# A change to a kernel

A Trainium2 kernel in Tile. Each change is traced through the code before it is run; then its result is given, and at the end why.

## The inputs

From the reference program:

~~~python
D_MODEL = 2048
BATCH = 1
SEQ = 256
DEPTH = 1
HEAD_DIM = 128
N_ATTN_HEADS = 8
ATTN_WIDTH = N_ATTN_HEADS * HEAD_DIM
CONV_CHANNELS = D_MODEL - ATTN_WIDTH
CONV_GROUPS = 8
MIX_WIDTH = ATTN_WIDTH + CONV_CHANNELS
IN_COLS = 3 * ATTN_WIDTH + 2 * CONV_CHANNELS
MOBA_BLOCK = 256
MOBA_TOPK = 3
Q_CHUNK = 64
CONV_WIDTH = 31
D_FF = 4 * D_MODEL
RMS_EPS = 1e-6
LN_EPS = 1e-5
kernel_name = 'hybrid_moba_conformer_layer'
_drawn_inputs = setup_inputs
def setup_inputs(seed: int = 0) -> dict:
    key = jax.random.key(seed)
    ks = jax.random.split(key, 14)
    f32 = jnp.float32
    def nrm(k, shape, scale):
        return jax.random.normal(k, shape, f32) * scale
    def gain(k, shape):
        return 1.0 + 0.02 * jax.random.normal(k, shape, f32)
    return {
        'x': nrm(ks[0], (BATCH, SEQ, D_MODEL), 1.0),
        'g_mix_pre': gain(ks[1], (DEPTH, D_MODEL)),
        'w_in': nrm(ks[2], (DEPTH, D_MODEL, IN_COLS), D_MODEL ** -0.5),
        'b_glu': nrm(ks[3], (DEPTH, 2 * CONV_CHANNELS), 0.02),
        'w_dw': nrm(ks[4], (DEPTH, CONV_WIDTH, CONV_CHANNELS), CONV_WIDTH ** -0.5),
        'b_dw': nrm(ks[5], (DEPTH, CONV_CHANNELS), 0.02),
        'ln_conv_g': gain(ks[6], (DEPTH, CONV_CHANNELS)),
        'ln_conv_b': nrm(ks[7], (DEPTH, CONV_CHANNELS), 0.02),
        'w_out': nrm(ks[8], (DEPTH, MIX_WIDTH, D_MODEL), MIX_WIDTH ** -0.5),
        'g_mix_post': gain(ks[9], (DEPTH, D_MODEL)),
        'g_ffn_pre': gain(ks[10], (DEPTH, D_MODEL)),
        'w_ff1': nrm(ks[11], (DEPTH, D_MODEL, D_FF), D_MODEL ** -0.5),
        'w_ff2': nrm(ks[12], (DEPTH, D_FF, D_MODEL), D_FF ** -0.5),
        'g_ffn_post': gain(ks[13], (DEPTH, D_MODEL)),
    }
def setup_inputs(seed=0):
    import zlib
    import numpy as np
    out = dict(_drawn_inputs(seed))
    spreads = {}
    factors = {'g_mix_pre': 3.007,
     'b_glu': 3.7,
     'ln_conv_g': 12.554,
     'ln_conv_b': 13.633,
     'g_mix_post': 3.733,
     'g_ffn_pre': 13.565,
     'g_ffn_post': 17.232,
     'b_dw': 5.899}
    for name, (base, spread) in spreads.items():
        noise = np.random.default_rng([zlib.crc32(name.encode()), seed]).standard_normal(out[name].shape)
        drawn = base * np.exp(spread * noise) if base else spread * noise
        out[name] = __import__('jax').numpy.asarray(drawn.astype(out[name].dtype))
    for name, factor in factors.items():
        out[name] = (out[name] * factor).astype(out[name].dtype)
    return out
~~~

## The kernel

This version passes the check below. Lines that stand in the diff are not repeated here, as marked.

~~~python
from collections import deque
from contextlib import ExitStack
import concourse.bass as bass
import concourse.tile as tile
from concourse import mybir
from concourse.masks import make_identity
from concourse._compat import with_exitstack
F32 = mybir.dt.float32
F32R = mybir.dt.float32r
BF16 = mybir.dt.bfloat16
AF = mybir.ActivationFunctionType
ALU = mybir.AluOpType
AX = mybir.AxisListType
P = 128
S = 256
NT = S // P
D = 2048
KD = D // P
AW = 1024
NH = 8
HD = 128
CC = 1024
GC = CC // P
CW = 31
PAD = CW - 1
FF = 8192
G = 512
CH = 1024
RMS_EPS = 1e-6
LN_EPS = 1e-5
MASKED = -1e36
@with_exitstack
def tile_hybrid_layer(
# ... lines 34 to 57 stand in the diff
    stat = ctx.enter_context(tc.tile_pool(name="stat", bufs=2))
    pmain = ctx.enter_context(tc.tile_pool(name="pmain", bufs=2, space=bass.MemoryType.PSUM))
    paux = ctx.enter_context(tc.tile_pool(name="paux", bufs=4, space=bass.MemoryType.PSUM))
    def aux(name):
        return paux.tile([P, G], F32, tag="aux", name=name)
    def acc():
        return pmain.tile([P, 2, G], F32, tag="mm", name="mm")
    due = {}
    filler = deque()
    clock = [0]
    rate = [4]
    def later(n, fn, *args):
        due.setdefault(clock[0] + n, deque()).append((fn, args))
    def tick():
        clock[0] += 1
        for fn, args in due.pop(clock[0], ()):
            fn(*args)
# ... lines 75 to 87 stand in the diff
        eng = nc.vector
        if pool_lo[0] and clock[0] % pool_lo[0] == 0:
            eng = nc.gpsimd
        eng.tensor_sub(lo[:, :n], raw[:, :n], hi[:, :n].bitcast(F32))
        return view(hi), view(lo)
    def mm_rows(ps, a, ak, t, wh, wl, nk, first, last):
# ... lines 94 to 123 stand in the diff
                o = ps[:, b, :].rearrange("p (h s) -> p h s", h=2)
                cs = slice(b * P, (b + 1) * P)
                st, en = first and j == 0, last and j == nk - 1
                low = lambda: nc.tensor.matmul(o[:, 0, tok], wl[:, j, cs], a[:, ak + j, 0, tok],
                                               start=False, stop=False)
                if en:
                    low()
# ... lines 131 to 158 stand in the diff
        nc.scalar.activation(tb, ps[:, :, S:], AF.Copy)
        z = pool.tile([P, 2, S], F32, tag="z", name="z", bufs=2)
        nc.vector.tensor_add(z, ps[:, :, :S], tb)
        return z
    def over(a, n):
        return a[:, None, :].to_broadcast([P, n, S])
    def rsqrt_row(ss, prev4, name):
        v4 = stat.tile([P, 1], F32, name=f"v4_{name}")
        nc.vector.tensor_scalar(v4, ss, 4.0 / D, prev4, op0=ALU.mult, op1=ALU.add)
        y = stat.tile([P, 1], F32, name=f"y_{name}")
        nc.scalar.activation(y, ss, AF.Sqrt, scale=4.0 / D, bias=prev4)
        nc.vector.reciprocal(y, y)
        t = stat.tile([P, 1], F32, name=f"t_{name}")
        nc.vector.tensor_scalar(t, v4, y, y, op0=ALU.mult, op1=ALU.mult)
        yn = stat.tile([P, 1], F32, name=f"yn_{name}")
        nc.vector.tensor_scalar_mul(yn, y, -1.0)
        r = stat.tile([P, 1], F32, name=f"r_{name}")
        nc.vector.tensor_scalar(r, t, -3.0, yn, op0=ALU.add, op1=ALU.mult)
        return r
    def sums_before(cols, n, name):
        s = stat.tile([P, 1], F32, name=f"sb_{name}")
        nc.vector.reduce_sum(s, cols[:, :n], axis=AX.X)
        p4 = stat.tile([P, 1], F32, name=f"p4_{name}")
        nc.vector.tensor_scalar(p4, s, 4.0 / D, 4.0 * RMS_EPS, op0=ALU.mult, op1=ALU.add)
        return p4
    def square_sum(dst, src):
        junk = stat.tile([P, G], BF16, name="junk", bufs=1)
        nc.scalar.activation(junk[:, :src.shape[-1]], src, AF.Square, accum_out=dst)
    def token_rows(rs, dst):
        p = aux("prow")
# ... lines 189 to 291 stand in the diff
                filler.append(tap(g + b, k) if k else first(g + b))
    def gate_out(ps, g, sig):
        z = merged(ph1, ps)
        nc.gpsimd.tensor_mul(z, z, over(Rx, 2))
        for b in range(2):
            nc.scalar.activation(sig[:, b, :], z[:, b, :], AF.Sigmoid, bias=col("bglu", GC + g + b))
    def value_out(ps, g, sig):
        z = merged(ph1, ps)
        nc.gpsimd.tensor_mul(z, z, over(Rx, 2))
        for b in range(2):
            nc.vector.scalar_tensor_tensor(hpad[:, g + b, PAD:], z[:, b, :], col("bglu", g + b),
                                           sig[:, b, :], op0=ALU.add, op1=ALU.mult)
# ... lines 304 to 321 stand in the diff
        nc.gpsimd.tensor_mul(tt, z, over(R, 2))
        return tt
    def scores(pair, qT, kT, pT):
        sc = ph1.tile([P, 2, 3 * P], F32, tag="sc", name="sc", bufs=2)
        mx = stat.tile([P, 2, 2], F32, name="mx")
        sm = stat.tile([P, 2, 2], F32, name="sm")
        for h in range(2):
            p = aux("psc")
            nc.tensor.matmul(p[:, :P], qT[:, h, :P], kT[:, h, :P], start=True, stop=True)
            nc.tensor.matmul(p[:, P:3 * P], qT[:, h, P:], kT[:, h, :], start=True, stop=True)
            slope = 2.0 ** (-8.0 * (2 * pair + h + 1) / NH)
            nc.vector.scalar_tensor_tensor(sc[:, h, :], dist, slope, p[:, :3 * P],
                                           op0=ALU.mult, op1=ALU.add)
        nc.vector.reduce_max(mx[:, :, 0], sc[:, :, :P], axis=AX.X)
        nc.vector.reduce_max(mx[:, :, 1], sc[:, :, P:], axis=AX.X)
        nc.vector.tensor_scalar_mul(mx, mx, -1.0)
        parts = [(h, t, sc[:, h, :P] if t == 0 else sc[:, h, P:]) for h in range(2) for t in range(NT)]
        for h, t, s in parts:
            nc.scalar.activation(s, s, AF.Exp, bias=mx[:, h, t:t + 1], accum_out=sm[:, h, t:t + 1])
# ... lines 341 to 347 stand in the diff
            for j in range(3):
                nc.tensor.transpose(p[:, j * P:(j + 1) * P], sc[:, h, j * P:(j + 1) * P], ident)
            nc.scalar.activation(pT[:, h, :], p[:, :3 * P], AF.Copy)
    def split(dst, kb, n, src):
        hi = dst[:, kb:kb + n, 0, :]
        nc.scalar.activation(hi, src, AF.Copy)
        nc.vector.tensor_sub(dst[:, kb:kb + n, 1, :], src, hi.bitcast(F32))
    def values(half, pTs, v):
        for b in range(2):
            p = aux("pav").rearrange("p (j s) -> p j s", j=2)
            for j in range(2):
                h = 2 * b + j
                hs = slice(h * HD, (h + 1) * HD)
# ... lines 361 to 398 stand in the diff
        tn = lnt("tn")
        nc.vector.tensor_mul(tn, rs, rs)
        nc.vector.tensor_mul(tn, tn, v1)
        nc.vector.tensor_scalar(tn, tn, -0.5, 1.5, op0=ALU.mult, op1=ALU.add)
        nc.vector.tensor_mul(rs, rs, tn)
        nc.vector.tensor_mul(y, y, over(rs, GC))
        for g in range(GC):
            last = nc.scalar.activation(ysq[:, g, :], y[:, g, :], AF.Silu,
# ... lines 407 to 432 stand in the diff
            square_sum(ssq[t][:, c:c + 1], pc[:, t, :])
            nc.gpsimd.tensor_mul(pc[:, t, :], pc[:, t, :], gbc_mix[:, c * G:(c + 1) * G])
    part.append(mg)
    p4m = [None] * NT
# ... lines 437 to 457 stand in the diff
            square_sum(ss[:, c:c + 1], xs[:, t, c * G:(c + 1) * G])
        tot = stat.tile([P, 1], F32, name="toth")
# ... lines 460 to 472 stand in the diff
    KQ = QF // P
    ssf = [stat.tile([P, 4], F32, name=f"ssf{t}") for t in range(NT)]
    p4f = [None] * NT
    def relu_squared(ps, ua, kb):
        z = merged(ph2, ps)
        t = ph2.tile([P, 2, S], F32, name="rl", bufs=2)
        nc.vector.scalar_tensor_tensor(t, z, 0.0, over(Rf, 2), op0=ALU.max, op1=ALU.mult)
# ... lines 480 to 492 stand in the diff
    gbc_ffn = ph2.tile([P, D], F32, name="gbc_ffn")
    nc.gpsimd.dma_start(gbc_ffn, g_ffn_post.to_broadcast([P, D]))
# ... lines 495 to 501 stand in the diff
        for c in range(4):
            cs = slice(c * G, (c + 1) * G)
            nc.vector.scalar_tensor_tensor(fp[:, t, cs], fp[:, t, cs], r, xs[:, t, cs],
                                           op0=ALU.mult, op1=ALU.add)
            nc.sync.dma_start(out2[t * P:(t + 1) * P, cs], fp[:, t, cs])
    def before_out():
        for t in range(NT):
            p4f[t] = sums_before(ssf[t], 3, f"f{t}")
    for q in range(NQ):
# ... lines 511 to 528 stand in the diff
            nc.vector.tensor_add(fc, ps, fc)
            if end:
                for t in range(NT):
# ... lines 532 to 541 stand in the diff
    import concourse.tile as _tile
    from concourse import mybir as _mybir
# ... lines 544 to 551 stand in the diff
    args.append(nc.dram_tensor("out_0_dram", (1, S, D), F32, kind="ExternalOutput").ap())
    with _tile.TileContext(nc) as tc:
        tile_hybrid_layer(tc, *args)
    r = _run(nc, [arrays], core_ids=[0])
    return r.results[0]["out_0_dram"]
~~~

## The check

Each version is built for the chip and then run in the instruction-level simulator with its race detector on. The run must end, and the outputs must be finite and agree with the reference within bounds. A version can fail by a data race, a semaphore race, a deadlock, NaN or inf, wrong values, a read of memory that it has not written, or a refusal by the build. The simulator fills memory that was never written with NaN and refuses most reads of bytes that still belong to an earlier tile. Tile gives a tile its slot at its first write; tiles of one tag take their slots in the order in which the code first writes them, while other ready work may be reordered; a deadlock over slots is found when the kernel is built.

## Change 1, to the kernel above

~~~diff
--- before.py
+++ after.py
@@ -34,24 +34,15 @@
     ctx: ExitStack,
     tc: tile.TileContext,
     x: bass.AP,
-    g_mix_pre: bass.AP,
-    w_in: bass.AP,
-    b_glu: bass.AP,
-    w_dw: bass.AP,
-    b_dw: bass.AP,
-    ln_conv_g: bass.AP,
-    ln_conv_b: bass.AP,
-    w_out: bass.AP,
+    xt: bass.AP,
+    vecs: bass.AP,
+    weights: bass.AP,
     g_mix_post: bass.AP,
-    g_ffn_pre: bass.AP,
-    w_ff1: bass.AP,
-    w_ff2: bass.AP,
     g_ffn_post: bass.AP,
     out: bass.AP,
 ):
     nc = tc.nc
     x2, out2 = x[0], out[0]
-    w_in, w_out, w_ff1, w_ff2 = w_in[0], w_out[0], w_ff1[0], w_ff2[0]
     const = ctx.enter_context(tc.tile_pool(name="const", bufs=1))
     wpool = ctx.enter_context(tc.tile_pool(name="wpool", bufs=1))
     apool = ctx.enter_context(tc.tile_pool(name="apool", bufs=1))
@@ -75,13 +66,15 @@
         for _ in range(min(rate[0], len(filler))):
             filler.popleft()()
     pool_lo = [0]
-    def load_w(w, k0, nk, c0, width):
+    words = [0]
+    def load_w(nk, width):
         n = nk * width
+        chunk, at = divmod(words[0], CH)
+        words[0] += n
         def view(t):
             return t[:, :n].rearrange("p (k c) -> p k c", k=nk)
         raw = wpool.tile([P, CH], F32, tag="raw", name="raw", bufs=RAW_BUFS)
-        nc.sync.dma_start(
-            view(raw), w[k0 * P:(k0 + nk) * P, c0:c0 + width].rearrange("(k p) c -> p k c", p=P))
+        nc.sync.dma_start(raw[:, :n], weights[chunk, :, at:at + n])
         hi = wpool.tile([P, CH], F32R, tag="whi", name="whi", bufs=SPLIT_BUFS)
         lo = wpool.tile([P, CH], F32R, tag="wlo", name="wlo", bufs=SPLIT_BUFS)
         nc.scalar.activation(hi[:, :n], raw[:, :n], AF.Copy)
@@ -94,30 +87,33 @@
         tok = slice(t * P, (t + 1) * P)
         for j in range(nk):
             h, l = a[:, ak + j, 0, tok], a[:, ak + j, 1, tok]
-            nc.tensor.matmul(ps[:, t, :], h, wh[:, j, :], start=first and j == 0, stop=False)
-            nc.tensor.matmul(ps[:, t, :], h, wl[:, j, :], start=False, stop=False)
-            nc.tensor.matmul(ps[:, t, :], l, wh[:, j, :], start=False, stop=last and j == nk - 1)
-    def group_rows(w, wk0, c0, a, ak0, nk, stagger=0, parts=None, on_first=None):
+            nc.tensor.matmul(ps, h, wh[:, j, :], start=first and j == 0, stop=False)
+            nc.tensor.matmul(ps, h, wl[:, j, :], start=False, stop=False)
+            nc.tensor.matmul(ps, l, wh[:, j, :], start=False, stop=last and j == nk - 1)
+    def group_rows(a, ak0, nk, stagger=0, on_first=None, during=()):
         ps = acc()
-        parts = parts or [(wk0, ak0, nk)]
-        chunks = [(wk + k, ak + k) for wk, ak, n in parts for k in range(0, n, 2)]
+        pt = [ps[:, t, :] for t in range(NT)]
+        if stagger:
+            pt[1] = acc()[:, 1, :]
         held = []
-        for c, (wk, ak) in enumerate(chunks):
-            wh, wl = load_w(w, wk, 2, c0, G)
-            first, last = c == 0, c == len(chunks) - 1
-            mm_rows(ps, a, ak, 0, wh, wl, 2, first, last)
-            if c >= len(chunks) - stagger:
-                held.append((ak, wh, wl, first, last))
+        for k in range(0, nk, 2):
+            wh, wl = load_w(2, G)
+            first, last = k == 0, k == nk - 2
+            mm_rows(pt[0], a, ak0 + k, 0, wh, wl, 2, first, last)
+            if k >= nk - 2 * stagger:
+                held.append((ak0 + k, wh, wl, first, last))
             else:
-                mm_rows(ps, a, ak, 1, wh, wl, 2, first, last)
+                mm_rows(pt[1], a, ak0 + k, 1, wh, wl, 2, first, last)
             if not (last and held):
                 tick()
         if held:
-            on_first(ps)
-            for ak, wh, wl, first, last in held:
-                mm_rows(ps, a, ak, 1, wh, wl, 2, first, last)
+            on_first(pt[0])
+            for n, (ak, wh, wl, first, last) in enumerate(held):
+                mm_rows(pt[1], a, ak, 1, wh, wl, 2, first, last)
+                if n < len(during):
+                    during[n]()
                 tick()
-        return ps
+        return pt[1] if stagger else ps
     def mm_cols(ps, a, ak, wh, wl, nk, first, last, tok=slice(0, S)):
         for j in range(nk):
             for b in range(2):
@@ -131,28 +127,25 @@
                 nc.tensor.matmul(o[:, :, tok], wh[:, j, cs], a[:, ak + j, :, tok], start=st, stop=en)
                 if not en:
                     low()
-    def group_cols(w, c0, a, sizes=(4, 4, 4, 4), before=None, stagger=False, between=None):
+    def group_cols(a, sizes=(4, 4, 4, 4), before=None, during=None):
         ps = acc()
         k, held = 0, []
         for c, nk in enumerate(sizes):
             if before:
                 before(c)
-            wh, wl = load_w(w, k, nk, c0, 2 * P)
+            wh, wl = load_w(nk, 2 * P)
             args = (ps, a, k, wh, wl, nk, k == 0, k + nk == KD)
             k += nk
-            if stagger:
+            if during:
                 mm_cols(*args, tok=slice(0, P))
                 held.append(args)
-                if c < len(sizes) - 1:
-                    tick()
+                during[c]()
             else:
                 mm_cols(*args)
                 tick()
-        if stagger:
-            between()
-            for args in held:
-                mm_cols(*args, tok=slice(P, S))
-                tick()
+        for args in held:
+            mm_cols(*args, tok=slice(P, S))
+            tick()
         return ps
     def merged(pool, ps):
         tb = pool.tile([P, 2, S], F32, tag="tb", name="tb", bufs=2)
@@ -189,103 +182,85 @@
         for t in range(NT):
             nc.tensor.transpose(p[:, t * P:(t + 1) * P], rs[t].to_broadcast([P, P]), ident)
         nc.vector.tensor_copy(dst, p[:, :S])
-    vec = const.tile([80, P], F32, name="vec")
-    rows = {}
-    at = 0
-    for name, src, n in (
-        ("gmix", g_mix_pre, KD), ("gffn", g_ffn_pre, KD), ("bglu", b_glu, 2 * GC),
-        ("bdw", b_dw, GC), ("lng", ln_conv_g, GC), ("lnb", ln_conv_b, GC),
-    ):
-        nc.scalar.dma_start(vec[at:at + n, :], src[0].rearrange("(r c) -> r c", c=P))
-        rows[name] = at
-        at += n
-    nvec = at
+    cols = const.tile([P, NVEC], F32, name="cols")
+    nc.gpsimd.dma_start(cols, vecs)
     ident = const.tile([P, P], F32, name="ident")
     make_identity(nc, ident)
-    pv = aux("pvec")
-    nc.tensor.transpose(pv[:, :nvec], vec[:nvec, :], ident[:nvec, :nvec])
-    cols = const.tile([P, 80], F32, name="cols")
-    nc.vector.tensor_copy(cols[:, :nvec], pv[:, :nvec])
     def col(name, j):
-        return cols[:, rows[name] + j:rows[name] + j + 1]
-    xs = apool.tile([P, NT, D], F32, name="xs")
-    xa = apool.tile([P, KD, 2, S], F32R, tag="a", name="xa")
-    def load_x(q):
-        for t in range(NT):
-            nc.sync.dma_start(xs[:, t, q * G:(q + 1) * G], x2[t * P:(t + 1) * P, q * G:(q + 1) * G])
+        return cols[:, VEC_AT[name] + j:VEC_AT[name] + j + 1]
+    def tap_col(g, k):
+        return col("taps", g * CW + k)
     def halves(dst, kb, src, gname, tok=slice(0, S)):
         nc.scalar.activation(dst[:, kb, 0, tok], src, AF.Copy, scale=col(gname, kb))
         nc.vector.scalar_tensor_tensor(dst[:, kb, 1, tok], src, col(gname, kb),
                                        dst[:, kb, 0, tok].bitcast(F32),
                                        op0=ALU.mult, op1=ALU.subtract)
-    def x_quarter(q):
-        for half in range(2):
-            pt = aux("pt")
-            for j in range(2):
-                kb = 4 * q + 2 * half + j
-                for t in range(NT):
-                    nc.tensor.transpose(pt[:, j * S + t * P:j * S + (t + 1) * P],
-                                        xs[:, t, kb * P:(kb + 1) * P], ident)
-            for j in range(2):
-                halves(xa, 4 * q + 2 * half + j, pt[:, j * S:(j + 1) * S], "gmix")
+    xa = apool.tile([P, KD, 2, S], F32R, tag="a", name="xa")
     p1 = ExitStack()
     ph1 = p1.enter_context(tc.tile_pool(name="ph1", bufs=1))
-    mean_w = const.tile([P, P], F32, name="mean_w")
-    nc.gpsimd.memset(mean_w, 1.0 / CC)
+    xsq = []
+    def x_piece(k0, nk):
+        xr = wpool.tile([P, CH], F32, tag="raw", name="xr", bufs=RAW_BUFS)
+        v = xr[:, :nk * S].rearrange("p (k s) -> p k s", k=nk)
+        nc.sync.dma_start(v, xt[:, k0:k0 + nk, :])
+        for j in range(nk):
+            halves(xa, k0 + j, v[:, j, :], "gmix")
+        sq = ph1.tile([P, 4, S], F32, tag=("v", "pT")[k0 // 4 % 2], name="xsq", bufs=2)
+        nc.gpsimd.tensor_mul(sq[:, :nk, :], v, v)
+        xsq.append(sq[:, :nk, :])
+    ones = const.tile([P, P], F32, name="ones")
+    nc.gpsimd.memset(ones, 1.0)
     eps4 = const.tile([P, 1], F32, name="eps4")
     nc.gpsimd.memset(eps4, 4.0 * RMS_EPS)
-    one = const.tile([P, 1], F32, name="one")
-    nc.gpsimd.memset(one, 1.0)
-    hpad = ph1.tile([P, GC, S + PAD], F32, name="hpad")
+    yx = apool.tile([P, GC * (2 * S + PAD)], F32, tag="yx", name="yx")
+    hpad = yx[:, :GC * (S + PAD)].rearrange("p (g s) -> p g s", g=GC)
+    y = yx[:, GC * (S + PAD):].rearrange("p (g s) -> p g s", g=GC)
     nc.gpsimd.memset(hpad[:, :, :PAD], 0.0)
-    y = ph1.tile([P, GC, S], F32, tag="yc", name="y")
     ma = ph1.tile([P, KD, 2, S], F32R, name="ma")
     Rx = const.tile([P, S], F32, name="Rx")
     Rq = const.tile([P, S], F32, name="Rq")
     r_x = []
+    def lnt(name):
+        return ph1.tile([P, S], F32, tag="lnt", name=name, bufs=4)
     def x_scales():
-        for t in range(NT):
-            ss = stat.tile([P, 4], F32, name="ssx")
-            for c in range(4):
-                square_sum(ss[:, c:c + 1], xs[:, t, c * G:(c + 1) * G])
-            tot = stat.tile([P, 1], F32, name="totx")
-            nc.vector.reduce_sum(tot, ss, axis=AX.X)
-            r_x.append(rsqrt_row(tot, eps4, f"x{t}"))
+        tot = lnt("totx")
+        for n, sq in enumerate(xsq):
+            d = lnt("dx") if n else tot
+            nc.vector.reduce_sum(d, sq.rearrange("p k s -> p s k"), axis=AX.X)
+            if n:
+                nc.gpsimd.tensor_add(tot, tot, d)
+        later(1, x_columns, tot)
+    def x_columns(tot):
+        p = aux("pss")
+        for t in range(NT):
+            nc.tensor.matmul(p[:, t:t + 1], tot[:, t * P:(t + 1) * P], ones[:, :1], start=True, stop=True)
+        for t in range(NT):
+            ss = stat.tile([P, 1], F32, name="ssx")
+            nc.vector.tensor_copy(ss, p[:, t:t + 1])
+            r_x.append(rsqrt_row(ss, eps4, f"x{t}"))
         later(1, x_rows)
     def x_rows():
         token_rows(r_x, Rx)
         nc.vector.tensor_scalar_mul(Rq, Rx, HD ** -0.5)
-    taps = const.tile([P, GC, CW], F32, name="taps")
     dist = const.tile([P, 3 * P], F32, name="dist")
-    gbc_mix = apool.tile([P, D], F32, tag="gbc", name="gbc_mix")
-    def tables():
-        dw_rows = ph1.tile([CW, CC], F32, tag="v", name="dw_rows", bufs=2)
-        nc.gpsimd.dma_start(dw_rows, w_dw[0])
-        pw = aux("pw")
-        for g in range(GC):
-            nc.tensor.transpose(pw[:, g * 32:g * 32 + CW], dw_rows[:, g * P:(g + 1) * P],
-                                ident[:CW, :CW])
-        nc.vector.tensor_copy(taps, pw[:, :GC * 32].rearrange("p (g k) -> p g k", k=32)[:, :, :CW])
+    def distances():
         nc.gpsimd.iota(dist[:, :P], pattern=[[1, P]], base=0, channel_multiplier=-1,
                        allow_small_or_imprecise_dtypes=True)
         nc.gpsimd.iota(dist[:, P:], pattern=[[1, 2 * P]], base=-P, channel_multiplier=-1,
                        allow_small_or_imprecise_dtypes=True)
-        dmask = ph1.tile([P, 3 * P], F32, tag="pT", name="dmask", bufs=2)
+        dmask = ph1.tile([P, 3 * P], F32, tag="sc", name="dmask", bufs=2)
         nc.gpsimd.tensor_scalar(dmask, dist, 0.0, MASKED, op0=ALU.is_gt, op1=ALU.mult)
         nc.gpsimd.tensor_add(dist, dist, dmask)
-        nc.gpsimd.dma_start(gbc_mix, g_mix_post.to_broadcast([P, D]))
+    first_sizes = (1, 1, 2, 4, 4, 4)
     def x_before(c):
-        if c in (0, 3, 4, 5):
-            q = (0, None, None, 1, 2, 3)[c]
-            load_x(q)
-            x_quarter(q)
+        x_piece(sum(first_sizes[:c]), first_sizes[c])
     def tap_work(g):
         def first(g):
             return lambda: nc.vector.tensor_scalar(
-                y[:, g, :], hpad[:, g, :S], taps[:, g, 0:1], col("bdw", g), op0=ALU.mult, op1=ALU.add)
+                y[:, g, :], hpad[:, g, :S], tap_col(g, 0), col("bdw", g), op0=ALU.mult, op1=ALU.add)
         def tap(g, k):
             return lambda: nc.vector.scalar_tensor_tensor(
-                y[:, g, :], hpad[:, g, k:k + S], taps[:, g, k:k + 1], y[:, g, :],
+                y[:, g, :], hpad[:, g, k:k + S], tap_col(g, k), y[:, g, :],
                 op0=ALU.mult, op1=ALU.add)
         for k in range(CW):
             for b in range(2):
@@ -304,18 +279,16 @@
         tap_work(g)
     for i in range(4):
         sig = ph1.tile([P, 2, S], F32, tag="sig", name="sig")
-        c0 = 3 * AW + i * 2 * P
         if i == 0:
-            ps = group_cols(w_in, c0 + CC, xa, sizes=(1, 1, 2, 4, 4, 4), before=x_before)
+            ps = group_cols(xa, sizes=first_sizes, before=x_before)
             x_scales()
             tick()
-            tables()
-            pool_lo[0] = 4
+            distances()
+            later(2, gate_out, ps, 0, sig)
+            pool_lo[0] = POOL_LO
         else:
-            ps = group_cols(w_in, c0 + CC, xa)
-        later(1, gate_out, ps, 2 * i, sig) if i == 0 else gate_out(ps, 2 * i, sig)
-        ps = group_cols(w_in, c0, xa)
-        value_out(ps, 2 * i, sig)
+            gate_out(group_cols(xa), 2 * i, sig)
+        value_out(group_cols(xa), 2 * i, sig)
     def head_cols(ps, R, tag):
         z = merged(ph1, ps)
         tt = ph1.tile([P, 2, S], F32, tag=tag, name=tag)
@@ -341,7 +314,7 @@
         nc.vector.reciprocal(sm, sm)
         for h, t, s in parts:
             nc.vector.tensor_scalar_mul(s, s, sm[:, h, t:t + 1])
-        later(2, weights_t, sc, pT)
+        later(3, weights_t, sc, pT)
     def weights_t(sc, pT):
         for h in range(2):
             p = aux("ppt")
@@ -361,38 +334,23 @@
                 nc.tensor.matmul(p[:, j, :], v[:, 0, hs], pTs[b][:, j, :2 * P], start=True, stop=False)
                 nc.tensor.matmul(p[:, j, P:], v[:, 1, hs], pTs[b][:, j, 2 * P:], start=False, stop=True)
             split(ma, 4 * half + 2 * b, 2, p)
-    for half in range(2):
-        pTs = []
-        for b in range(2):
-            c0 = half * G + b * 2 * P
-            qT = head_cols(group_cols(w_in, c0, xa), Rq, "qT")
-            kT = head_cols(group_cols(w_in, AW + c0, xa), Rx, "kT")
-            pT = ph1.tile([P, 2, 3 * P], F32, tag="pT", name="pT", bufs=2)
-            pTs.append(pT)
-            later(2, scores, 2 * half + b, qT, kT, pT)
-        ps = group_rows(w_in, 0, 2 * AW + half * G, xa, 0, KD)
-        v = ph1.tile([P, NT, G], F32, tag="v", name="v", bufs=2)
-        for t in range(NT):
-            nc.scalar.activation(v[:, t, :], ps[:, t, :], AF.Copy, scale=r_x[t])
-        later(1, values, half, pTs, v)
-    def lnt(name):
-        return ph1.tile([P, S], F32, tag="lnt", name=name, bufs=4)
     def channel_mean(src, name):
         tot = lnt(f"tot_{name}")
         nc.vector.reduce_sum(tot, src.rearrange("p g s -> p s g"), axis=AX.X)
         p = aux(f"pm_{name}")
-        nc.tensor.matmul(p[:, :S], mean_w, tot, start=True, stop=True)
+        nc.tensor.matmul(p[:, :S], ones, tot, start=True, stop=True)
         return p[:, :S]
     ysq = hpad[:, :, :S]
     def ln_1():
         assert not filler
-        mu = channel_mean(y, "mu")
+        mu = lnt("mu")
+        nc.vector.tensor_scalar_mul(mu, channel_mean(y, "mu"), 1.0 / CC)
         nc.vector.tensor_sub(y, y, over(mu, GC))
         nc.scalar.activation(ysq, y, AF.Square)
     def ln_2():
         var = channel_mean(ysq, "var")
         v1 = lnt("v1")
-        nc.vector.tensor_scalar_add(v1, var, LN_EPS)
+        nc.vector.tensor_scalar(v1, var, 1.0 / CC, LN_EPS, op0=ALU.mult, op1=ALU.add)
         rs = lnt("rs")
         nc.scalar.activation(rs, v1, AF.Sqrt)
         nc.vector.reciprocal(rs, rs)
@@ -407,26 +365,45 @@
                                         bias=col("lnb", g), scale=col("lng", g))
         with tc.issue_after(last.ins):
             warm = stat.tile([P, 1], F32, name="warm")
-            nc.scalar.activation(warm, one, AF.Sqrt)
+            nc.scalar.activation(warm, eps4, AF.Sqrt)
         for b in range(4):
             split(ma, GC + 2 * b, 2, ysq[:, 2 * b:2 * b + 2, :])
-    mg = ph1.tile([P, NT, G], F32, tag="yc", name="mg3")
+    def ln_when_ready():
+        if filler:
+            later(1, ln_when_ready)
+        else:
+            ln_1()
+            later(4, ln_2)
+    for half in range(2):
+        pTs = []
+        for b in range(2):
+            qT = head_cols(group_cols(xa), Rq, "qT")
+            kT = head_cols(group_cols(xa), Rx, "kT")
+            pT = ph1.tile([P, 2, 3 * P], F32, tag="pT", name="pT", bufs=2)
+            pTs.append(pT)
+            later(3, scores, 2 * half + b, qT, kT, pT)
+        if half:
+            later(1, ln_when_ready)
+        ps = group_rows(xa, 0, KD)
+        v = ph1.tile([P, NT, G], F32, tag="v", name="v", bufs=2)
+        for t in range(NT):
+            nc.scalar.activation(v[:, t, :], ps[:, t, :], AF.Copy, scale=r_x[t])
+        later(1, values, half, pTs, v)
+    gbc_mix = ph1.tile([P, D], F32, name="gbc_mix")
+    nc.gpsimd.dma_start(gbc_mix, g_mix_post.to_broadcast([P, D]))
     part = []
     for c in range(3):
-        if c == 1:
-            later(1, ln_1)
-            later(5, ln_2)
-        ps = group_rows(w_out, 0, c * G, ma, 0, NH)
-        if c < 2:
-            pc = ph1.tile([P, NT, G], F32, tag="v", name="part", bufs=2)
-        else:
-            pc = ph1.tile([P, NT, G], F32, tag="part", name="part")
+        ps = group_rows(ma, 0, NH)
+        pc = ph1.tile([P, NT, G], F32, tag="v" if c < 2 else "pT", name="part", bufs=2)
         nc.scalar.activation(pc, ps, AF.Copy)
         part.append(pc)
     pool_lo[0] = 0
+    mg = ph1.tile([P, NT, G], F32, tag="pT", name="mg", bufs=2)
+    xs = apool.tile([P, NT, D], F32, tag="yx", name="xs")
+    nc.sync.dma_start(xs, x2.rearrange("(t p) d -> p t d", p=P))
     ssq = [stat.tile([P, 4], F32, name=f"ssq{t}") for t in range(NT)]
     for c in range(3):
-        ps = group_rows(w_out, NH, c * G, ma, NH, GC)
+        ps = group_rows(ma, NH, GC)
         pc = part[c]
         nc.vector.tensor_add(pc, ps, pc)
         for t in range(NT):
@@ -437,21 +414,21 @@
     ha = apool.tile([P, KD, 2, S], F32R, tag="a", name="ha")
     r_f = [None] * NT
     def mix_scale(t, ps):
-        square_sum(ssq[t][:, 3:4], ps[:, t, :])
-        nc.vector.tensor_mul(mg[:, t, :], ps[:, t, :], gbc_mix[:, 3 * G:])
+        square_sum(ssq[t][:, 3:4], ps)
+        nc.vector.tensor_mul(mg[:, t, :], ps, gbc_mix[:, 3 * G:])
         return rsqrt_row(ssq[t][:, 3:4], p4m[t], f"m{t}")
-    def hidden(t, r):
+    def hidden(t, r, c):
+        hs = xs[:, t, c * G:(c + 1) * G]
+        nc.vector.scalar_tensor_tensor(hs, part[c][:, t, :], r, hs, op0=ALU.mult, op1=ALU.add)
+    def hidden_t(t, c):
         tok = slice(t * P, (t + 1) * P)
-        for c in range(4):
-            hs = xs[:, t, c * G:(c + 1) * G]
-            nc.vector.scalar_tensor_tensor(hs, part[c][:, t, :], r, hs, op0=ALU.mult, op1=ALU.add)
-            for half in range(2):
-                pt = aux("pt")
-                for j in range(2):
-                    kb = 4 * c + 2 * half + j
-                    nc.tensor.transpose(pt[:, j * P:(j + 1) * P], xs[:, t, kb * P:(kb + 1) * P], ident)
-                for j in range(2):
-                    halves(ha, 4 * c + 2 * half + j, pt[:, j * P:(j + 1) * P], "gffn", tok)
+        for half in range(2):
+            pt = aux("pt")
+            for j in range(2):
+                kb = 4 * c + 2 * half + j
+                nc.tensor.transpose(pt[:, j * P:(j + 1) * P], xs[:, t, kb * P:(kb + 1) * P], ident)
+            for j in range(2):
+                halves(ha, 4 * c + 2 * half + j, pt[:, j * P:(j + 1) * P], "gffn", tok)
     def hidden_scale(t):
         ss = stat.tile([P, 4], F32, name="ssh")
         for c in range(4):
@@ -460,13 +437,21 @@
         nc.vector.reduce_sum(tot, ss, axis=AX.X)
         r_f[t] = rsqrt_row(tot, eps4, f"h{t}")
     def first_tokens(ps):
-        hidden(0, mix_scale(0, ps))
+        r = mix_scale(0, ps)
+        for c in range(4):
+            hidden(0, r, c)
     def before_last():
         for t in range(NT):
             p4m[t] = sums_before(ssq[t], 3, f"m{t}")
     later(2, before_last)
-    ps = group_rows(w_out, 0, 3 * G, ma, 0, KD, stagger=HOLD, on_first=first_tokens)
-    r_m1 = mix_scale(1, ps)
+    idle = lambda: None
+    ps1 = group_rows(ma, 0, KD, stagger=HOLD, on_first=first_tokens,
+                     during=(idle, idle, lambda: hidden_t(0, 0), lambda: hidden_t(0, 1)))
+    r_m1 = mix_scale(1, ps1)
+    for c in range(4):
+        hidden(1, r_m1, c)
+    for c in range(2, 4):
+        hidden_t(0, c)
     Rf = const.tile([P, S], F32, name="Rf")
     NQ = 4
     QF = FF // NQ
@@ -480,13 +465,16 @@
         nc.scalar.activation(ua[:, kb:kb + 2, 0, :], t, AF.Square)
         nc.gpsimd.tensor_mul(t, t, t)
         nc.vector.tensor_sub(ua[:, kb:kb + 2, 1, :], t, ua[:, kb:kb + 2, 0, :].bitcast(F32))
-    def second_tokens():
-        hidden(1, r_m1)
-        later(1, hidden_scale, 0)
-        later(2, hidden_scale, 1)
-        later(3, token_rows, r_f, Rf)
-    pool_lo[0] = 1
-    ps_first = group_cols(w_ff1, 0, ha, stagger=True, between=second_tokens)
+    def second_tokens(*cs):
+        def run():
+            for c in cs:
+                hidden_t(1, c)
+        return run
+    pool_lo[0] = POOL_FIRST
+    later(3, hidden_scale, 0)
+    later(4, hidden_scale, 1)
+    later(6, token_rows, r_f, Rf)
+    ps_first = group_cols(ha, during=(idle, idle, second_tokens(0), second_tokens(1, 2, 3)))
     pool_lo[0] = 0
     p1.close()
     ph2 = ctx.enter_context(tc.tile_pool(name="ph2", bufs=1))
@@ -495,7 +483,7 @@
     fp = ph2.tile([P, NT, D], F32, name="fp")
     def out_scale(t, ps):
         fc = fp[:, t, 3 * G:]
-        nc.vector.tensor_add(fc, ps[:, t, :], fc)
+        nc.vector.tensor_add(fc, ps, fc)
         square_sum(ssf[t][:, 3:4], fc)
         nc.vector.tensor_mul(fc, fc, gbc_ffn[:, 3 * G:])
         r = rsqrt_row(ssf[t][:, 3:4], p4f[t], f"f{t}")
@@ -511,18 +499,20 @@
         ua = ph2.tile([P, KQ, 2, S], F32R, tag="ua", name="ua")
         for c in range(QF // (2 * P)):
             first = q == 0 and c == 0
-            ps = ps_first if first else group_cols(w_ff1, q * QF + c * 2 * P, ha)
-            relu_squared(ps, ua, 2 * c)
+            if first:
+                later(3, relu_squared, ps_first, ua, 0)
+            else:
+                relu_squared(group_cols(ha), ua, 2 * c)
         for c in range(4):
             end = q == NQ - 1
             fc = fp[:, :, c * G:(c + 1) * G]
             if end and c == 3:
                 later(1, before_out)
-                ps = group_rows(w_ff2, q * KQ, c * G, ua, 0, KQ, stagger=HOLD,
+                ps = group_rows(ua, 0, KQ, stagger=HOLD,
                                 on_first=lambda ps: out_scale(0, ps))
                 out_scale(1, ps)
                 continue
-            ps = group_rows(w_ff2, q * KQ, c * G, ua, 0, KQ)
+            ps = group_rows(ua, 0, KQ)
             if q == 0:
                 nc.scalar.activation(fc, ps, AF.Copy)
                 continue
@@ -532,10 +522,47 @@
                     square_sum(ssf[t][:, c:c + 1], fc[:, t, :])
                     nc.gpsimd.tensor_mul(fc[:, t, :], fc[:, t, :], gbc_ffn[:, c * G:(c + 1) * G])
 RAW_BUFS = 4
-SPLIT_BUFS = 4
+SPLIT_BUFS = 6
 HOLD = 4
-_INS = ["x", "g_mix_pre", "w_in", "b_glu", "w_dw", "b_dw", "ln_conv_g", "ln_conv_b", "w_out",
-        "g_mix_post", "g_ffn_pre", "w_ff1", "w_ff2", "g_ffn_post"]
+POOL_LO = 4
+POOL_FIRST = 2
+_VECS = (("gmix", KD), ("gffn", KD), ("bglu", 2 * GC), ("bdw", GC), ("lng", GC), ("lnb", GC),
+         ("taps", GC * CW))
+VEC_AT = {n: sum(c for _, c in _VECS[:i]) for i, (n, _) in enumerate(_VECS)}
+NVEC = sum(c for _, c in _VECS)
+def _layout(i):
+    import numpy as np
+    def block(w, k0, nk, c0, width):
+        n = CH // width
+        b = w[k0 * P:(k0 + nk) * P, c0:c0 + width].reshape(nk // n, n, P, width)
+        return b.transpose(0, 2, 1, 3).reshape(nk // n, P, CH)
+    w_in, w_out, w_ff1, w_ff2 = (np.asarray(i[n])[0] for n in ("w_in", "w_out", "w_ff1", "w_ff2"))
+    W = 2 * P
+    b = []
+    for g in range(4):
+        b += [block(w_in, 0, KD, 3 * AW + CC + g * W, W), block(w_in, 0, KD, 3 * AW + g * W, W)]
+    for h in range(2):
+        for p in range(2):
+            b += [block(w_in, 0, KD, s * AW + h * G + p * W, W) for s in range(2)]
+        b.append(block(w_in, 0, KD, 2 * AW + h * G, G))
+    b += [block(w_out, k0, NH, c * G, G) for k0 in (0, NH) for c in range(3)]
+    b.append(block(w_out, 0, KD, 3 * G, G))
+    for q in range(4):
+        b += [block(w_ff1, 0, KD, q * D + c * W, W) for c in range(D // W)]
+        b += [block(w_ff2, q * KD, KD, c * G, G) for c in range(4)]
+    def columns(v):
+        return np.asarray(v).reshape(-1, P).T
+    taps = np.asarray(i["w_dw"])[0].reshape(CW, GC, P).transpose(2, 1, 0).reshape(P, GC * CW)
+    vecs = [columns(i[n]) for n in ("g_mix_pre", "g_ffn_pre", "b_glu", "b_dw", "ln_conv_g", "ln_conv_b")]
+    x = np.asarray(i["x"])
+    return {
+        "x": x,
+        "xt": x[0].T.reshape(KD, P, S).transpose(1, 0, 2),
+        "vecs": np.concatenate(vecs + [taps], axis=1),
+        "weights": np.concatenate(b),
+        "g_mix_post": np.asarray(i["g_mix_post"]),
+        "g_ffn_post": np.asarray(i["g_ffn_post"]),
+    }
 def kernel(**inputs):
     import numpy as _np
     import concourse.bacc as _bacc
@@ -544,8 +571,8 @@
     from concourse.bass_utils import run_bass_kernel_spmd as _run
     nc = _bacc.Bacc("TRN2", target_bir_lowering=False, num_devices=1)
     arrays, args = {}, []
-    for name in _INS:
-        a = _np.ascontiguousarray(inputs[name])
+    for name, a in _layout(inputs).items():
+        a = _np.ascontiguousarray(a)
         arrays[f"in_{name}_dram"] = a
         args.append(nc.dram_tensor(f"in_{name}_dram", a.shape, _mybir.dt.from_np(a.dtype),
                                    kind="ExternalInput").ap())
~~~

### Trace

1. Hunks, in diff order.
 - Signature: takes `xt`, `vecs`, `weights`; the separate weight and vector inputs go.
 - `load_w`: reads `weights[chunk, :, at:at + n]` through the counter `words`.
 - `group_rows`: `pt` list; a staggered call takes a second `acc()`.
 - `group_cols`: `during` callbacks replace `stagger`/`between`.
 - Setup: `cols` by DMA; `x_piece` uses tags `raw`, `v`, `pT`; `hpad` and `y` become views of `yx`; `x_scales`/`x_columns` use `lnt` and an `aux` bank.
 - Conv loop, `later(3, ...)` delays, `ones` instead of `mean_w`, `ln_when_ready`.
 - `part`/`mg` in tags `v`/`pT`; `xs` in tag `yx`; `gbc_mix` in `ph1`.
 - `hidden`/`hidden_t` split; `relu_squared` of `ps_first` delayed.
 - `SPLIT_BUFS` 6, `_layout`, `kernel`.

2. Does the flat weight stream match the order of use? `block` at width 256 gives n=4, so each chunk is [128, 4*256] with k outer. Sizes (1,1,2,4,4,4) take at=0, 256, 512 of chunk 0, then whole chunks 1, 2, 3. At width 512, n=2 and `load_w(2, G)` takes a whole chunk.
 Order: gate (`+ CC`) then value, four times; per half q,k,q,k,v; `w_out` k0=0 for c=0..2, then k0=8, then column 3G in full; per q eight ff1 blocks and four ff2 blocks. `QF` = 2048 = D and `KQ` = 16 = KD. `ps_first` consumes the q=0, c=0 block, and the loop skips that load. It agrees.
 `_layout` keys follow the argument order. `VEC_AT` follows the concatenation: 16+16+16+8+8+8+248 = 320 columns. Taps land at g*31+k, as `tap_col` reads them.

3. Is the stagger sound in PSUM? `pmain` has two slots of two banks, `paux` four banks, eight in all. The last `w_out` group uses A bank 0 and B bank 1. Chunks 0-3 write both; chunks 4-7 write A, are held, then write B. `on_first` reads only A. Held `whi`/`wlo` number four of six. The next `acc()` takes A's slot, whose readers are `mix_scale(0, ps)`; the one after takes B's, read by `mix_scale(1, ps1)`. `out_scale` receives [P, G] slices in both calls. No cycle.

4. Tag `v` has two slots, but `x_piece` puts k0=0, 1, 2, 8 there, and all reductions stand in `x_scales` after the group. Does that deadlock? The k0=2 multiply needs the slot of k0=0, so it needs `reduce_sum(tot, xsq[0])`. That reduce reads only xsq[0] and writes `totx`, the first `lnt` tile; it is ready once the first multiply is done, and ready work may be reordered.
 Strict code order would be a cycle: `xr` of k0=2, 4, 8 and 12 would hold all four `raw` slots when the weight load of c=5 wants one. With reordering: reduce 0 runs, multiply 2 proceeds, raw frees; reduce 1 frees the slot for k0=8. `pT` holds k0=4 and 12 only. `lnt` has four slots: `totx` stays, and each `dx` is freed by its `tensor_add`. Nothing in the chain waits on a later tile, so it closes.

5. Scales. `tot` is the per-channel-lane sum over k. `nc.tensor.matmul(p[:, t:t + 1], tot[...], ones[:, :1])` gives [tokens, 1], both operands written fp32. The second `start=True` clears only bits of the bank (the Trainium skill's PSUM page), and the first column is finished data. Nothing accumulates.
 Reductions over k=1 are over a size-1 last axis of [P, S, 1]; mathematically a copy.
 Timing: with T the clock after six ticks, `x_columns` runs at T+1 and `x_rows` at T+2; `later(2, gate_out...)` is issued at T+1 and runs at T+3. `Rx` precedes its first read. `value_out` follows T+5, after `sig` is written.

6. Attention delays. With kT done at T, scores run at T+3 and weights_t at T+6. The next qT is written after T+4, so the single-buffer qT was read first. The second pair: scores T+11, weights_t T+14, row group to T+16, values T+17. `values(1)` runs at the first tick of part c=0, having written only `ma` 4-7 by then; the chunk before it reads `ma` 0-1, and later chunks read 4-7 after the write. Closed by `later(1, values, half, pTs, v)`.

7. Is `filler` empty for `assert not filler`? 248 items, four per tick: 24 conv ticks after the first `tap_work` take 96; 152 remain, 38 ticks; 40 ticks pass before `ln_when_ready`. It also reschedules itself if work remains. `ln_2` runs four ticks later, inside the eight-tick v group, before any read of `ma` 8-15.
 `mu` and `v1` are multiplied by 1/CC, matching the change from `mean_w` to `ones`.

8. Sharing. `yx` holds 2288 + 2048 = 4336 floats; views are disjoint and exact. `xs` follows `ln_2`, whose last `split` reads `ysq`, so the release precedes the DMA. Order in `pT`: xsq4, xsq12, four pT tiles, part 2, mg; part 2 and mg fill the two slots. In `v`: part 0 and part 1 replace the two v tiles, last read by `values`. `dmask` in `sc` is gone before scores.

9. FFN entry. hidden_t(0, 0..1) run in the held loop, (0, 2..3) after, so all first tokens of `ha` exist before `group_cols(ha, ...)`. second_tokens covers c=0..3 by callback 3, before the held loop reads `tok=slice(P, S)`. `ha` takes the `a` slot after xa's last v group.
 With clock C: hidden_scale at C+3 and C+4, token_rows at C+6, relu_squared at C+4+3 = C+7, after `Rf`. The c=1 group holds the other PSUM slot, c=2 waits for ps_first, read at C+7. No cycle.

10. Space, per partition.
 - const: 1280+512+512+1024+1024+1536+1024 = 6912, plus eps4 32.
 - wpool: 16384+24576+24576 = 65536.
 - apool: 32768+17344 = 50112.
 - ph1: v 8192, pT 8192, ma 32768, lnt 4096, sc 6144, tb and z 8192, sig/qT/kT 6144, gbc_mix 8192, total 81920.
 - stat: junk 1024 and about 58 names, two slots of 32 bytes, 3712.
 Sum 209248, under about 208 KiB. The earlier version summed near 212000, so this one is smaller. `ph2` is below `ph1`.

11. Engine legality. The Pool multiplies and adds touch SBUF only; `z` is in SBUF after `merged`. `halves` now reads SBUF or PSUM, one PSUM input at most. Removed names (`one`, `mean_w`, `taps`, `rows`) have no printed remaining use; `warm` reads `eps4`, written by memset.

12. No fault was found. The riskiest access is the third `xsq` tile in the two-slot tag `v`; it closes because `nc.vector.reduce_sum(d, ...)` of the first piece is ready early. What risk remains is a build deadlock there. The forecast is a pass.

Verdict before the run: it passes the check (chance of passing: 82 in 100).

### Result

The version passed the check.

## Why change 1 passed

A near version read memory that it had not written, or went out of bounds:

~~~text
RuntimeError: Attempt to read data for sbuf tensor Rf_3218 (id: 489) accessed memory that's uninitialized
~~~

From that version to this one:

~~~diff
--- before.py
+++ after.py
@@ -500,6 +500,8 @@
         for c in range(QF // (2 * P)):
             first = q == 0 and c == 0
-            ps = ps_first if first else group_cols(ha)
-            relu_squared(ps, ua, 2 * c)
+            if first:
+                later(3, relu_squared, ps_first, ua, 0)
+            else:
+                relu_squared(group_cols(ha), ua, 2 * c)
         for c in range(4):
             end = q == NQ - 1
~~~

The riskiest order is between `token_rows(r_f, Rf)` and the first `relu_squared`, which reads `over(Rf, 2)`. `Rf` is allocated without a memset, and the only printed write is `nc.vector.tensor_copy(dst, p[:, :S])` in `token_rows`.

Let C be the clock when `later(6, token_rows, r_f, Rf)` is queued. The call with `during` does not tick in its first loop. Its held loop ticks four times, so it returns at C+4. `token_rows` is traced at C+6.

Here `later(3, relu_squared, ps_first, ua, 0)` is queued at C+4 and runs at C+7, during the c=1 group's ticks C+5 to C+8. So `Rf` is written first, and `ua` blocks 0 and 1 exist well before the first `group_rows(ua, 0, KQ)`.

The near version called `relu_squared(ps, ua, 2 * c)` directly after the group, at C+4, two ticks before the write was traced. Its message names `Rf_3218` as uninitialized, which fits that read exactly. The message does not name the reading instruction, but `relu_squared` is the only reader of `Rf` in the code, and its call for c=1 comes after tick C+8, so the first call is the read.

The rule comes from the code and the message: a read traced before the writing call sees no earlier write to depend on, so Tile does not make the read wait for that write. The build makes no complaint, and the simulator finds memory never written.

On a chip. No chip run of this version is shown, and a pass in the simulator leaves that open.

The trace in hindsight. Step 9 decided it: its clocks C+3, C+4, C+6 and C+7 recount correctly, and the near run's `Rf` message confirms that this order matters. Step 12 named the third `xsq` tile as the riskiest access; the pass settles its open doubt about a build deadlock, since the kernel was built. Step 4 relied on the stated freedom to reorder ready work. Step 7 took the filler count from `tap_work`, which the kernel and the diff print between them; 248 − 96 = 152, or 38 ticks against 40, recounts. Step 10's sum of 209248 bytes recounts, as does 58 names in `stat`.

To carry over. When work is moved into tick callbacks, write down the clock at which each callback writes a tile and the clock at which each direct call reads it. A group that ticks fewer times than the writer's delay leaves the tile unwritten at a read placed right after it.
